# A change to a kernel

A Trainium2 kernel in Tile for eight cores. Each change is traced through the code before it is run; then its result is given, and at the end why.

## The inputs

From the reference program:

~~~python
D_MODEL = 2048
BATCH = 1
SEQ = 512
DEPTH = 1
D_MIX = D_MODEL
ROPE_THETA = 10000.0
RMS_EPS = 1e-6
NEG_INF = -1e30
TINY = 1e-30
Q_BLOCK = 128
WIDTH_A = D_MIX // 2
HEAD_DIM_A = 128
N_HEADS_A = WIDTH_A // HEAD_DIM_A
N_KV_A = 2
GROUP_A = N_HEADS_A // N_KV_A
KV_A = N_KV_A * HEAD_DIM_A
CMP_BLOCK = 32
CMP_STRIDE = 16
CMP_HIDDEN = 256
SEL_BLOCK = 64
SEL_TOPK = 16
SEL_Q_CHUNK = 32
WIN_A = 512
FORCE_SCORE = 1e4
WIDTH_B = D_MIX - WIDTH_A
HEAD_DIM_B = 64
N_HEADS_B = WIDTH_B // HEAD_DIM_B
N_KV_B = 2
GROUP_B = N_HEADS_B // N_KV_B
KV_B = N_KV_B * HEAD_DIM_B
WIN_B = 128
IN_SIZES = (WIDTH_A, KV_A, KV_A, KV_A, KV_A, KV_A, KV_A, WIDTH_A, 3 * N_HEADS_A,
            WIDTH_B, KV_B, KV_B, WIDTH_B)
D_IN = 2 * WIDTH_A + 6 * KV_A + 3 * N_HEADS_A + 2 * WIDTH_B + 2 * KV_B
kernel_name = 'nsa_swa_sink_hybrid_block'
_drawn_inputs = setup_float32
def setup_float32(seed: int = 0) -> dict:
    key = jax.random.key(0)
    ks = jax.random.split(key, 12)
    def nrm(k, shape, scale):
        return jax.random.normal(k, shape, jnp.float32) * scale
    flat_in = CMP_BLOCK * HEAD_DIM_A
    return {
        'x': nrm(ks[0], (BATCH, SEQ, D_MODEL), 1.0),
        'w_in': nrm(ks[1], (DEPTH, D_MODEL, D_IN), D_MODEL ** -0.5),
        'cmp_k_w1': nrm(ks[2], (DEPTH, flat_in, CMP_HIDDEN), flat_in ** -0.5),
        'cmp_k_w2': nrm(ks[3], (DEPTH, CMP_HIDDEN, HEAD_DIM_A), CMP_HIDDEN ** -0.5),
        'cmp_v_w1': nrm(ks[4], (DEPTH, flat_in, CMP_HIDDEN), flat_in ** -0.5),
        'cmp_v_w2': nrm(ks[5], (DEPTH, CMP_HIDDEN, HEAD_DIM_A), CMP_HIDDEN ** -0.5),
        'cmp_k_pos': nrm(ks[6], (DEPTH, CMP_BLOCK, HEAD_DIM_A), 0.1),
        'cmp_v_pos': nrm(ks[7], (DEPTH, CMP_BLOCK, HEAD_DIM_A), 0.1),
        'sinks': nrm(ks[8], (DEPTH, N_HEADS_B), 1.0),
        'w_out': nrm(ks[9], (DEPTH, D_MIX, D_MODEL), D_MIX ** -0.5),
        'norm_g': 1.0 + nrm(ks[10], (DEPTH, D_MODEL), 0.01),
        'final_g': 1.0 + nrm(ks[11], (D_MODEL,), 0.01),
    }
def setup_float32(seed=0):
    import zlib
    import numpy as np
    out = dict(_drawn_inputs(seed))
    spreads = {}
    factors = {'cmp_k_w1': 2.782,
     'cmp_k_w2': 2.803,
     'cmp_k_pos': 8.0,
     'cmp_v_pos': 12.824,
     'sinks': 36.586,
     'norm_g': 8.0,
     'final_g': 33.758}
    for name, (base, spread) in spreads.items():
        noise = np.random.default_rng([zlib.crc32(name.encode()), seed]).standard_normal(out[name].shape)
        drawn = base * np.exp(spread * noise) if base else spread * noise
        out[name] = __import__('jax').numpy.asarray(drawn.astype(out[name].dtype))
    for name, factor in factors.items():
        out[name] = (out[name] * factor).astype(out[name].dtype)
    return out
def setup_inputs():
    return {k: jnp.asarray(v).astype(jnp.bfloat16) for k, v in setup_float32(0).items()}
~~~

## The kernel

This version passes the check below.

~~~python
import contextlib
import numpy as np
import concourse.bass as bass
from concourse import mybir
from concourse.libnrt import PhysicalAddress, get_dma_mask_from_physical, logical_to_physical_core_id
bf = mybir.dt.bfloat16
fh = mybir.dt.float16
f32 = mybir.dt.float32
AF = mybir.ActivationFunctionType
OP = mybir.AluOpType
AX = mybir.AxisListType
RG = [list(range(8))]
NEG = -1e30
def input_shard_spec():
    a = ("core_a", "core_b", "hbm")
    return {
        "cmp_k_w1": (None, a, None),
        "cmp_v_w1": (None, a, None),
        "cmp_k_pos": (None, a, None),
        "cmp_v_pos": (None, a, None),
        "sinks": (None, ("core_a", "core_b")),
        "w_out": (None, None, a),
        "final_g": (a,),
    }
def _tables():
    import ml_dtypes
    tok = np.stack([np.r_[np.arange(0, 128), np.arange(384, 512)],
                    np.r_[np.arange(128, 256), np.arange(256, 384)]])
    inv128 = 10000.0 ** (-np.arange(0, 128, 2) / 128)
    inv64 = 10000.0 ** (-np.arange(0, 64, 2) / 64)
    a128 = np.concatenate([inv128, inv128])[:, None]
    a64 = np.concatenate([inv64] * 4)[:, None]
    tq = np.zeros((2, 128, 4, 256), np.float32)
    for th in range(2):
        t = tok[th][None, :]
        tq[th, :, 0] = np.cos(a128 * t)
        tq[th, :, 1] = np.sin(a128 * t)
        tq[th, :, 2] = np.cos(a64 * t)
        tq[th, :, 3] = np.sin(a64 * t)
    ab = np.zeros((8, 128, 2), np.float32)
    ab[:, :, 0] = 1.0
    ab[2:4, :, 0] = 0.0
    ab[2:4, :, 1] = 1.0
    tkb = np.zeros((8, 128, 2, 2, 32), np.float32)
    tkb[:, :, 0] = 1.0
    for th in range(2):
        for s in range(2):
            t = tok[th][s * 128:(s + 1) * 128][:, None]
            tkb[6 + th, :, 0, s] = np.cos(t * inv64[None])
            tkb[6 + th, :, 1, s] = np.sin(t * inv64[None])
    q, k = np.arange(128)[:, None], np.arange(128)[None]
    tu = np.concatenate([np.where(k <= q, 0, NEG), np.where(k > q, 0, NEG)], 1)
    cm = np.zeros((2, 128, 66), np.float32)
    for th in range(2):
        for s in range(2):
            c = np.arange(32)[None]
            ok = (c * 16 + 31 <= tok[th][s * 128:(s + 1) * 128][:, None]) & (c < 31)
            cm[th, :, s * 32:(s + 1) * 32] = np.where(ok, 0, NEG)
            cm[th, :, 64 + s] = ok.any(1)
    p128 = np.zeros((128, 128), np.float32)
    p64 = np.zeros((128, 128), np.float32)
    for m in range(128):
        if m < 64:
            p128[m + 64, m] = -1
        else:
            p128[m - 64, m] = 1
        if m % 64 < 32:
            p64[m + 32, m] = -1
        else:
            p64[m - 32, m] = 1
    cb = np.concatenate([np.eye(128), p128, p64], 1).astype(np.float16)
    b16 = ml_dtypes.bfloat16
    return (tq.reshape(2, 128, 1024).astype(np.float16), ab, tkb.reshape(8, 128, 128).astype(np.float16), tu.astype(b16), cm.astype(b16), cb)
def kernel(tc, ins, outs):
    nc = tc.nc
    out = outs[0][0].rearrange("(n p) d -> n p d", p=128)
    x = ins["x"][0]
    w_in = ins["w_in"][0]
    tq_d, ab_d, tkb_d, tu_d, cm_d, cb_d = [nc.inline_tensor(a, name="ct%d" % n) for n, a in enumerate(_tables())]
    sp, pe, dve, act, pool = nc.sync, nc.tensor, nc.vector, nc.scalar, nc.gpsimd
    pid = sp.partition_id()
    ci = pid // 2
    th = pid % 2
    vpid = dve.partition_id()
    vg = vpid // 4
    vth = vpid % 2
    ppid = pe.partition_id()
    pg_ = ppid // 4
    pth = ppid % 2
    qpid = pool.partition_id()
    qth = qpid % 2
    Dep, Cls, Rsn = mybir.DependencyInfo, mybir.DependencyClass, mybir.DependencyReason
    def nosync(a, b):
        return
    def after(a, b):
        tc.add_manual_dep(a.ins, b.ins.name, Dep(Cls.Sync, Rsn.DATA), reason="gate")
    ET = mybir.EngineType
    with tc.sbuf_pool(name="sb", bufs=1) as sb, tc.sbuf_pool(name="wk", bufs=2) as wk, \
            tc.psum_pool(name="ps", bufs=2) as ps, contextlib.ExitStack() as stack, \
            tc.manual_schedule(engines={ET.PE, ET.DVE, ET.Activation, ET.SP, ET.Pool}):
        def mm_bank(shape, dt=f32):
            return ps.tile(shape, dt, name="mm", tag="mm", bufs=2)
        def ss_bank(shape, dt=f32):
            return ps.tile(shape, dt, name="ss", tag="ss", bufs=3)
        def tt_bank():
            return ps.tile([128, 8, 128], fh, name="tt", tag="tt", bufs=1)
        cexp = sb.tile([128, 2], f32, name="cexp")
        dve.memset(cexp[:], -0.5)
        ep = sb.tile([128, 2, 8], f32, name="ep")
        dve.memset(ep[:, 0], 1e-6 / 4)
        dve.memset(ep[:, 1], 1e-6 / 8)
        junk = sb.tile([128, 8], f32, name="junk")
        cb = sb.tile([128, 384], fh, name="cb")
        act.dma_start(out=cb[:], in_=cb_d[:, :])
        act.activation(junk[:, 0:2], cexp[:], AF.Tanh)
        gr = sb.tile([24, 128], bf, name="gr")
        act.dma_start(out=gr[0:16], in_=ins["norm_g"][0].rearrange("(k p) -> k p", p=128))
        act.dma_start(out=gr[16:20], in_=ins["cmp_k_pos"][0])
        act.dma_start(out=gr[20:24], in_=ins["cmp_v_pos"][0])
        idh, pm128, pm64 = cb[:, 0:128], cb[:, 128:256], cb[:, 256:384]
        xt = sb.tile([128, 2, 2048], bf, name="xt")
        xrow = x.rearrange("(n p) d -> n p d", p=128)
        for s in range(2):
            tile_i = th if s == 0 else 3 - th
            for hf in range(2):
                sp.dma_start(out=xt[:, s, hf * 1024:(hf + 1) * 1024],
                             in_=xrow[bass.ds(tile_i, 1), :, hf * 1024:(hf + 1) * 1024].rearrange("n p d -> p (n d)"))
        w4 = w_in.rearrange("(k p) n -> p k n", p=128)
        def load_w(name, col, parts=1, gate=None):
            t = sb.tile([128, 16, 256], bf, name=name, tag="w", bufs=5)
            n = 16 // parts
            for q in range(parts):
                load_part(t, col, q * n, (q + 1) * n, gate if q == 0 else None)
            return t
        def load_part(t, col, k0, k1, gate):
            d = sp.dma_start(out=t[:, k0:k1], in_=w4[:, k0:k1, bass.ds(col, 256)])
            if gate is not None:
                after(d, gate)
        i2 = pid // 4
        i3 = pid // 6
        wkk = load_w("wkk", ci * 256 + i3 * 256 + 1024, 2)
        wv = load_w("wv", ci * 512 + i2 * 652 + i3 * 652 + 1792, 2)
        tq = sb.tile([128, 4, 256], fh, name="tq")
        tqv = tq_d.rearrange("v p f -> p v f")[:, bass.ds(th, 1), :].rearrange("p v (a b) -> p (v a) b", a=4)
        sp.dma_start(out=tq[:, 0:2], in_=tqv[:, 0:2])
        ab = sb.tile([128, 2], f32, name="ab")
        sp.dma_start(out=ab[:], in_=ab_d.rearrange("v p f -> p v f")[:, bass.ds(pid, 1), :].rearrange("p v f -> p (v f)"))
        tkb = sb.tile([128, 2, 2, 32], fh, name="tkb")
        sp.dma_start(out=tkb[:], in_=tkb_d.rearrange("v p f -> p v f")[:, bass.ds(pid, 1), :].rearrange("p v (a b c) -> p (v a) b c", a=2, b=2))
        wqa = load_w("wqa", ci * 256, 2)
        w1 = sb.tile([128, 2, 4, 256], bf, name="w1")
        for kv, n in enumerate(("cmp_k_w1", "cmp_v_w1")):
            sp.dma_start(out=w1[:, kv], in_=ins[n][0].rearrange("(l d) h -> d l h", d=128))
        vr = sb.tile([128, 8, 2, 128], fh, name="vr")
        kr = sb.tile([128, 8, 512], fh, name="kr")
        hr = sb.tile([128, 8, 128], fh, name="hr")
        yr = [sb.tile([128, 8, 256], bf, name="yr0"), sb.tile([128, 8, 512], bf, name="yr1")]
        yb0 = sb.tile([128, 8, 256], bf, name="yb0")
        er = [sb.tile([128, 8, 129], f32, name="er%d" % t) for t in range(4)]
        cc = stack.enter_context(tc.collective(replica_groups=RG, shared_outs=[t[:] for t in (kr, vr, hr, *yr, yb0, *er)], sems=10))
        nsem = iter(cc.sems)
        def exchange(dst_ap, src_ap, dst, a2a=False):
            sem = next(nsem)
            if a2a:
                n = cc.remote_dma_broadcast_einops(dst_ap, src_ap, remote_sem=sem, rearrange="R p S f -> S p R f")
            else:
                n = cc.remote_dma_broadcast_einops(dst_ap, src_ap, remote_sem=sem, repeat="R p f -> S p R f")
            cc.wait_inc(sem, n, acquire=[dst[:]])
        wz_ = sb.tile([128, 512], fh, name="wz_")
        dve.memset(wz_[:], 0)
        KB = sb.tile([128, 2, 4, 128], fh, name="KB")
        VB = sb.tile([128, 2, 2, 2, 128], fh, name="VB")
        Pc = sb.tile([128, 4, 128], fh, name="Pc")
        hsv = sb.tile([128, 2, 128], fh, name="hsv")
        KC = sb.tile([128, 2, 2, 528], fh, name="KC")
        mk = sb.tile([128, 6, 128], bf, name="mk")
        pool.memset(KB[:], 0)
        pool.memset(VB[:], 0)
        pool.memset(Pc[:], 0)
        pool.memset(hsv[:], 0)
        pool.memset(mk[:, 1], NEG)
        pool.memset(mk[:, 2], 0)
        wrm = ps.tile([128, 512], f32, name="oA", tag="oA", bufs=1)
        def warm(n):
            for _ in range(n):
                pe.matmul(wrm[:], wz_[:, 0:128], wz_[:], start=True, stop=True)
        pe.matmul(wrm[:, 0:128], wz_[:, 0:128], wz_[:, bass.ds(pth * 128, 128)], start=True, stop=True)
        pe.matmul(wrm[:, 0:128], wz_[:, 0:128], wz_[:, bass.ds(pg_ * 128, 128)], start=True, stop=True)
        warm(6)
        ssq = sb.tile([128, 2, 4], f32, name="ssq")
        rst = sb.tile([128, 2], f32, name="rst")
        hT = sb.tile([128, 16, 2, 128], fh, name="hT")
        gf = sb.tile([128, 24], f32, name="gf")
        pg = ss_bank([128, 24])
        pe.matmul(pg[:], gr[:], idh[0:24, 0:24], start=True, stop=True)
        warm(6)
        def jn():
            return wk.tile([128, 1024], bf, name="jn", bufs=3)
        def msq(s):
            ms = wk.tile([128, 1], f32, name="ms")
            dve.scalar_tensor_tensor(junk[:, 4 * s:4 * s + 4], ssq[:, s], 1.0 / 2048, ep[:, 0, 0:4], OP.mult, OP.add, accum_out=ms[:])
            pool.tensor_tensor(rst[:, s:s + 1], ms[:], cexp[:, 0:1], OP.pow)
        def diag(s):
            dg = wk.tile([128, 128], fh, name="dg")
            pool.tensor_scalar(dg[:], idh, rst[:, s:s + 1], None, OP.mult)
            dgs.append(dg)
        dgs = []
        tu = sb.tile([128, 256], bf, name="tu")
        act.dma_start(out=tu[:], in_=tu_d[:, :])
        dve.tensor_copy(junk[:, 2:4], wz_[:, bass.ds(vpid // 6, 2)])
        dve.tensor_copy(junk[:, 2:4], wz_[:, bass.ds(vg + vpid % 4, 2)])
        pool.tensor_copy(junk[:, 4:6], wz_[:, bass.ds(qth, 2)])
        def sqd(s, a, b, j):
            dve.scalar_tensor_tensor(jn()[:, 0:b - a], xt[:, s, a:b], 1.0, xt[:, s, a:b], OP.mult, OP.mult, accum_out=ssq[:, s, j:j + 1])
        def sqa(s, a, b, j):
            act.activation(jn()[:, 0:b - a], xt[:, s, a:b], AF.Square, accum_out=ssq[:, s, j:j + 1])
        dve.memset(ssq[:], 0)
        sqd(0, 0, 512, 0)
        sqa(0, 512, 1024, 1)
        sqd(0, 1024, 1536, 2)
        sqa(0, 1536, 2048, 3)
        msq(0)
        diag(0)
        dve.tensor_copy(gf[:], pg[:])
        sqd(1, 0, 512, 0)
        sqa(1, 512, 1024, 1)
        sqd(1, 1024, 1536, 2)
        sqa(1, 1536, 2048, 3)
        msq(1)
        diag(1)
        def tgroup(s, q, on_dve):
            p = (mm_bank if q == 1 - s else ss_bank)([128, 4, 128])
            for k in range(4):
                kk = q * 4 + k
                pe.matmul(p[:, k], xt[:, s, kk * 128:(kk + 1) * 128], dgs[s][:], start=True, stop=True)
            if on_dve:
                dve.tensor_tensor(hT[:, q * 4:q * 4 + 4, s], p[:], gf[:, q * 4:q * 4 + 4].unsqueeze(2).to_broadcast([128, 4, 128]), OP.mult)
            else:
                for k in range(4):
                    kk = q * 4 + k
                    act.activation(hT[:, kk, s], p[:, k], AF.Copy, scale=gf[:, kk:kk + 1])
        def kpart(st, k0, k1):
            for c in range(2):
                for k in range(k0, k1):
                    pe.matmul(pk[:, c, st * 128:st * 128 + 128], wkk[:, k, c * 128:(c + 1) * 128], hT[:, k, st], start=(k == 0 and c == 0 and st == 0), stop=(k == 15 and c == 1 and st == 1))
        tgroup(0, 0, True)
        tgroup(0, 1, False)
        tgroup(0, 2, True)
        tgroup(0, 3, False)
        pk = mm_bank([128, 2, 256])
        kpart(0, 0, 4)
        tgroup(1, 0, True)
        tgroup(1, 1, True)
        kpart(0, 4, 8)
        tgroup(1, 2, True)
        tgroup(1, 3, False)
        kpart(1, 0, 4)
        kpart(0, 8, 16)
        kpart(1, 4, 16)
        pool.tensor_copy(mk[:, 0], tu[:, 0:128])
        pool.tensor_copy(mk[:, 3], tu[:, 0:128])
        pool.tensor_copy(mk[:, 4], tu[:, 128:256])
        pool.tensor_copy(mk[:, 5], tu[:, 0:128])
        for t in range(4):
            pool.memset(er[t][:], 0)
        def unit_chunk(p, w, c, k0, k1, last=None):
            m = None
            for k in range(k0, k1):
                m = pe.matmul(p[:, c], w[:, k, c * 128:(c + 1) * 128], hT[:, k].rearrange("p s t -> p (s t)"), start=(k == 0), stop=(k == 15))
                if k == 0 and last is not None:
                    nosync(m, last)
            return m
        def unit(w):
            p = mm_bank([128, 2, 256])
            unit_chunk(p, w, 1, 0, 16, unit_chunk(p, w, 0, 0, 16))
            return p
        def rope_raw(p, scale, cos, sin):
            raw = wk.tile([128, 512], fh, name="raw")
            act.activation(raw[:], p[:].rearrange("p c t -> p (c t)"), AF.Copy, scale=scale)
            rv = raw[:].rearrange("p (c t) -> p c t", c=2)
            t1 = wk.tile([128, 2, 256], fh, name="t1")
            t2 = wk.tile([128, 2, 256], fh, name="t2")
            dve.tensor_tensor(t1[:], rv, cos.unsqueeze(1).to_broadcast([128, 2, 256]), OP.mult)
            dve.tensor_tensor(t2[:], rv, sin.unsqueeze(1).to_broadcast([128, 2, 256]), OP.mult)
            return t1, t2
        def rope_rot(t, pm, dst):
            pr = ss_bank([128, 512])
            pe.matmul(pr[:], idh, t[0][:].rearrange("p c t -> p (c t)"), start=True, stop=False)
            pe.matmul(pr[:], pm, t[1][:].rearrange("p c t -> p (c t)"), start=False, stop=True)
            return act.copy(dst[:].rearrange("p c t -> p (c t)"), pr[:])
        mineV = sb.tile([128, 2, 4, 2, 128], fh, name="mineV")
        mineK = sb.tile([128, 2, 256], fh, name="mineK")
        tk = sb.tile([128, 2, 256], fh, name="tk")
        dve.tensor_scalar(tk[:, 0], tq[:, 0], ab[:, 0:1], ab[:, 1:2], OP.mult, OP.add)
        dve.tensor_scalar(tk[:, 1], tq[:, 1], ab[:, 0:1], None, OP.mult)
        rt = rope_raw(pk, 1.0, tk[:, 0], tk[:, 1])
        pv = mm_bank([128, 2, 256])
        def vslot(s, k0, k1, last):
            for k in range(k0, k1):
                m = pe.matmul(pv[:, s], hT[:, k, s], wv[:, k], start=(k == 0), stop=(k == 15))
                if k == 0 and last is not None:
                    nosync(m, last)
            return m
        vslot(0, 0, 10, None)
        gK = rope_rot(rt, pm128, mineK)
        exchange(kr[:], mineK[:].rearrange("p a b -> p (a b)"), kr)
        wqb = sb.tile([128, 16, 256], bf, name="wqb", tag="w", bufs=5)
        load_part(wqb, ci * 256 + 3608, 0, 4, gK)
        load_part(wqb, ci * 256 + 3608, 4, 8, None)
        lv = vslot(0, 10, 16, None)
        vslot(1, 0, 16, lv)
        pv4 = pv[:].rearrange("p s (b d) -> p s b d", d=64)
        pvc = pv[:, :, 0:128].rearrange("p s (c d) -> p s c d", d=32)
        mvf = mineV[:, :, 0].rearrange("p g s (a d) -> p s g a d", d=64)
        tc_ = sb.tile([128, 2, 4, 32], f32, name="tc_")
        ts_ = sb.tile([128, 2, 4, 32], f32, name="ts_")
        rb = sb.tile([128, 2, 6, 32], fh, name="rb")
        dve.tensor_tensor(tc_[:], pvc, tkb[:, 0].unsqueeze(2).to_broadcast([128, 2, 4, 32]), OP.mult)
        dve.tensor_tensor(ts_[:], pvc, tkb[:, 1].unsqueeze(2).to_broadcast([128, 2, 4, 32]), OP.mult)
        act.copy(mvf[:, :, 1, 1], pv4[:, :, 3])
        act.copy(rb[:, :, 4:6].rearrange("p s c d -> p s (c d)"), pv4[:, :, 2])
        vf = vpid // 6
        rbf = rb[:].rearrange("p s c d -> p s (c d)")
        dve.tensor_tensor(rb[:, :, 0:4:2], tc_[:, :, 0:4:2], ts_[:, :, 1:4:2], OP.subtract)
        dve.tensor_tensor(rb[:, :, 1:4:2], tc_[:, :, 1:4:2], ts_[:, :, 0:4:2], OP.add)
        act.copy(mvf[:, :, 0, 0], rb[:, :, 0:2].rearrange("p s c d -> p s (c d)"))
        dve.tensor_copy(mvf[:, :, 0, 1], rbf[:, :, bass.ds(vf * 64 + 64, 64)])
        dve.tensor_copy(mvf[:, :, 1, 0], rbf[:, :, bass.ds(128 - vf * 64, 64)])
        mv8 = mineV[:].rearrange("p g j s f -> p g j (s f)")
        gV = dve.tensor_copy(mv8[:, :, 1:4], mv8[:, :, 0:1].to_broadcast([128, 2, 3, 256]))
        exchange(vr[:].rearrange("p r s f -> p r (s f)"), mv8.rearrange("p g j f -> p (g j) f"), vr, True)
        load_part(wqb, ci * 256 + 3608, 8, 12, gV)
        load_part(wqb, ci * 256 + 3608, 12, 16, None)
        sp.dma_start(out=tq[:, 2:4], in_=tqv[:, 2:4])
        snk = sb.tile([128, 4], bf, name="snk")
        sp.dma_start(out=snk[:], in_=ins["sinks"][0:1, :].to_broadcast([128, 4]))
        cm = sb.tile([128, 66], bf, name="cm")
        sp.dma_start(out=cm[:], in_=cm_d.rearrange("v p f -> p v f")[:, bass.ds(th, 1), :].rearrange("p v f -> p (v f)"))
        w2 = sb.tile([128, 2, 2, 128], bf, name="w2")
        for kv, n in enumerate(("cmp_k_w2", "cmp_v_w2")):
            sp.dma_start(out=w2[:, kv], in_=ins[n][0].rearrange("(t p) d -> p t d", p=128))
        krv = kr[:].rearrange("p (i h) f -> p i h f", h=2)
        KCt = KC[:, :, :, 0:512].rearrange("p i g (t x) -> p i g t x", x=128)
        tsl = [slice(0, 4, 3), slice(1, 3)]
        mlr = sb.tile([128, 2, 4, 2, 32], fh, name="mlr")
        for kv in range(2):
            dve.tensor_copy(mlr[:, kv, :, :, 31], gf[:, 16 + 4 * kv:20 + 4 * kv].unsqueeze(2).to_broadcast([128, 4, 2]))
        for kv in range(2):
            for h in range(2):
                dve.tensor_copy(KCt[:, kv, :, tsl[h]], krv[:, kv, h].rearrange("p (g s x) -> p g s x", g=2, s=2))
        for kv in range(2):
            for g in range(2):
                src = KC[:, kv, g, bass.ds(vpid * 4, 496)].rearrange("p (c l) -> p l c", l=16)[:, 0:4]
                dve.tensor_copy(mlr[:, kv, :, g, 0:31], src)
        SA, SB = 128 ** -0.5, 0.125
        qa = sb.tile([128, 2, 256], fh, name="qa")
        pq = unit(wqa)
        rt = rope_raw(pq, SA, tq[:, 0], tq[:, 1])
        ph = ss_bank([128, 4, 64])
        for kv in range(2):
            for ht in range(2):
                for l in range(4):
                    pe.matmul(ph[:, kv * 2 + ht], w1[:, kv, l, ht * 128:(ht + 1) * 128], mlr[:, kv, l].rearrange("p a b -> p (a b)"), start=(l == 0), stop=(l == 3))
        mineH = sb.tile([128, 2, 4, 128], fh, name="mineH")
        for g in range(2):
            gH = act.copy(mineH[:, g].rearrange("p j (a b) -> p j a b", b=32), ph[:, :, g * 32:g * 32 + 32].unsqueeze(1).to_broadcast([128, 4, 4, 32]))
        exchange(hr[:], mineH[:].rearrange("p g j f -> p (g j) f"), hr, True)
        qb = sb.tile([128, 2, 256], fh, name="qb")
        pqb = mm_bank([128, 2, 256])
        unit_chunk(pqb, wqb, 0, 0, 6)
        rope_rot(rt, pm128, qa)
        unit_chunk(pqb, wqb, 0, 6, 16)
        wza = load_w("wza", ci * 256 + 2560, gate=gH)
        wzb = load_w("wzb", ci * 256 + 4888)
        wo = sb.tile([128, 16, 256], bf, name="wo", tag="w", bufs=5)
        sp.dma_start(out=wo[:], in_=ins["w_out"][0].rearrange("(k p) n -> p k n", p=128))
        xres = sb.tile([128, 4, 256], bf, name="xres")
        sp.dma_start(out=xres[:], in_=x.rearrange("(n p) d -> p n d", p=128)[:, :, bass.ds(pid * 256, 256)])
        fg = sb.tile([128, 256], bf, name="fg")
        sp.dma_start(out=fg[:], in_=ins["final_g"][None, :].to_broadcast([128, 256]))
        nm = sb.tile([128, 2, 2, 2], f32, name="nm")
        sums = sb.tile([128, 2, 2, 2], f32, name="sums")
        sc = sb.tile([128, 2, 2, 2], f32, name="sc")
        PA = [sb.tile([128, 2, 2, 256], fh, name="PA0"), sb.tile([128, 2, 2, 512], fh, name="PA1")]
        qsl = [slice(0, 128), slice(128, 256)]
        krg = kr[:].rearrange("p r f -> p (r f)")
        mkf = mk[:].rearrange("p a b -> p (a b)")
        sp1 = {}
        def s1a(h, br, alt=False):
            p = ps.tile([128, 4, 128], f32, name="s4", tag="oA", bufs=1) if alt else ss_bank([128, 4, 128])
            sp1[h, br] = p
            pe.matmul(p[:].rearrange("p (r s) x -> p r (s x)", r=2), qa[:, h, qsl[1]], kr[:, 4 + 2 * br:6 + 2 * br, bass.ds(pg_ * 256, 256)], start=True, stop=False)
            pe.matmul(p[:, 1], idh, mkf[:, bass.ds(pth * 128, 128)], start=False, stop=False)
            pe.matmul(p[:, 3], idh, mkf[:, bass.ds(pth * 128 + 256, 128)], start=False, stop=True)
            dve.tensor_reduce(nm[:, 1, h, br:br + 1], p[:].rearrange("p a b -> p (a b)"), AX.X, OP.max, negate=True)
        def e1a(h, br):
            act.activation(PA[1][:, h, br], sp1[h, br][:].rearrange("p a b -> p (a b)"), AF.Exp, bias=nm[:, 1, h, br:br + 1], accum_out=sums[:, 1, h, br:br + 1])
        def s0a(h):
            p = ss_bank([128, 2, 256])
            last = None
            for br in range(2):
                m = pe.matmul(p[:, br].rearrange("p (r x) -> p r x", r=2), qa[:, h, qsl[0]], kr[:, 4 + 2 * br:6 + 2 * br, bass.ds(pg_ * 256, 128)], start=True, stop=False)
                if last is not None:
                    nosync(m, last)
                last = pe.matmul(p[:, br], idh, mkf[:, bass.ds(pth * 256, 256)], start=False, stop=True)
            dve.tensor_reduce(nm[:, 0, h], p[:], AX.X, OP.max, negate=True)
            for br in range(2):
                act.activation(PA[0][:, h, br], p[:, br], AF.Exp, bias=nm[:, 0, h, br:br + 1], accum_out=sums[:, 0, h, br:br + 1])
        PB = [sb.tile([128, 4, 256], fh, name="PB%d" % s) for s in range(2)]
        nmb = sb.tile([128, 2, 4], f32, name="nmb")
        smb = sb.tile([128, 2, 4], f32, name="smb")
        es = sb.tile([128, 2, 4], f32, name="es")
        KBf = KB[:].rearrange("p e a b -> p e (a b)")
        spb = {}
        def sB(s, pr_):
            pb = ss_bank([128, 2, 256])
            for e in range(2):
                if s == 0:
                    pe.matmul(pb[:, e].rearrange("p (r x) -> p r x", r=2), qb[:, pr_, qsl[0]], KB[:, e, 0:4:2], start=True, stop=False)
                    pe.matmul(pb[:, e], idh, mkf[:, bass.ds(pth * 512, 256)], start=False, stop=True)
                else:
                    pe.matmul(pb[:, e, 0:128], qb[:, pr_, qsl[1]], KBf[:, e, bass.ds(pth * 128 + 128, 128)], start=True, stop=False)
                    pe.matmul(pb[:, e, 128:256], qb[:, pr_, qsl[1]], KB[:, e, 3], start=False, stop=False)
                    pe.matmul(pb[:, e], idh, mkf[:, bass.ds(pth * 128 + 384, 256)], start=False, stop=True)
            hs = slice(2 * pr_, 2 * pr_ + 2)
            dve.tensor_reduce(nmb[:, s, hs], pb[:], AX.X, OP.max, negate=True)
            dve.tensor_tensor(nmb[:, s, hs], nmb[:, s, hs], nsk[:, hs], OP.min)
            spb[s, pr_] = pb
        def eB(s, pr_):
            for e in range(2):
                hh = 2 * pr_ + e
                act.activation(PB[s][:, hh], spb[s, pr_][:, e], AF.Exp, bias=nmb[:, s, hh:hh + 1], accum_out=smb[:, s, hh:hh + 1])
        def sB_sink(s):
            dve.tensor_tensor(es[:, s], nmb[:, s], nsk[:], OP.subtract)
            act.activation(es[:, s], es[:, s], AF.Exp)
        def p_mini_a(s, h):
            dve.tensor_scalar(sc[:, s, h], sums[:, s, h], 1e-30, None, OP.max)
            dve.reciprocal(sc[:, s, h], sc[:, s, h])
            dve.tensor_tensor(sc[:, s, h], sc[:, s, h], gth[:, s, h, 1:3], OP.mult)
        def p_scale_a(s, h, e=dve):
            p_mini_a(s, h)
            for br in range(2):
                e.tensor_scalar(PA[s][:, h, br], PA[s][:, h, br], sc[:, s, h, br:br + 1], None, OP.mult)
        def p_scale_b(s):
            dve.tensor_tensor(smb[:, s], smb[:, s], es[:, s], OP.add)
            dve.reciprocal(smb[:, s], smb[:, s])
            for hh in range(4):
                dve.tensor_scalar(PB[s][:, hh], PB[s][:, hh], smb[:, s, hh:hh + 1], 0.5, OP.mult, OP.mult)
        PAT = [sb.tile([128, 8, 128], fh, name="PAT0"), sb.tile([128, 2, 8, 128], fh, name="PAT1")]
        PBT = [sb.tile([128, 8, 128], fh, name="PBT%d" % s) for s in range(2)]
        PcT = sb.tile([128, 4, 128], fh, name="PcT")
        def t1a(h, eng):
            pt = tt_bank()
            for br in range(2):
                for b in range(4):
                    pe.transpose(pt[:, br * 4 + b], PA[1][:, h, br, b * 128:(b + 1) * 128], idh)
            eng(PAT[1][:, h], pt[:])
        def t0a(eng):
            pt = tt_bank()
            for h in range(2):
                for br in range(2):
                    for b in range(2):
                        pe.transpose(pt[:, h * 4 + br * 2 + b], PA[0][:, h, br, b * 128:(b + 1) * 128], idh)
            eng(PAT[0][:], pt[:])
        def tB(s, eng):
            pt = tt_bank()
            for hh in range(4):
                for b in range(2):
                    pe.transpose(pt[:, hh * 2 + b], PB[s][:, hh, b * 128:(b + 1) * 128], idh)
            eng(PBT[s][:], pt[:])
        o = [None, None]
        def pvA(s, h):
            prs = []
            for br in range(2):
                for b in range(4 if s else 2):
                    prs.append((vr[:, 2 * br + b // 2, b % 2] if s else vr[:, 2 * br + b, 0], PAT[1][:, h, br * 4 + b] if s else PAT[0][:, h * 4 + br * 2 + b]))
            prs.append((vc[:], PcT[:, s * 2 + h]))
            for j, (l, r) in enumerate(prs):
                pe.matmul(o[s][:, h], l, r, start=(j == 0), stop=(j == len(prs) - 1))
        def pvB(s, pr_):
            for j in range(4):
                pe.matmul((o[s] if s else ob0)[:, 2 + pr_], VB[:, j // 2, s, j % 2], PBT[s][:, (2 * pr_ + j // 2) * 2 + j % 2], start=(j == 0), stop=(j == 3))
        pz = [None, None]
        zs = [sb.tile([128, 4, 128], bf, name="zs%d" % s) for s in range(2)]
        def zc(s, c):
            if c == 0:
                pz[s] = [mm_bank([128, 4, 128])] * 4
            if s == 0 and c == 2:
                pz[s] = pz[s][:2] + [mm_bank([128, 4, 128])] * 2
            w = wza if c < 2 else wzb
            for k in range(16):
                pe.matmul(pz[s][c][:, c], w[:, k, (c % 2) * 128:(c % 2) * 128 + 128], hT[:, k, s], start=(k == 0), stop=(k == 15))
        tzs = {}
        def zmul(s, c0, c1):
            dve.scalar_tensor_tensor(zs[s][:, c0:c1], tzs[s][:, c0:c1], 1.0, pz[s][c0][:, c0:c1], OP.add, OP.mult)
        def zfin(s, c0, c1, mul=True):
            tz = tzs[s] = wk.tile([128, 4, 128], f32, name="tz", bufs=2)
            act.activation(tz[:, c0:c1], pz[s][c0][:, c0:c1], AF.Tanh, scale=0.5)
            if mul:
                zmul(s, c0, c1)
        y = [sb.tile([128, 4, 128], bf, name="y%d" % s) for s in range(2)]
        def ymul(s, c0, c1, dst):
            dve.tensor_tensor(y[s][:, c0:c1], (o[s] if s or c0 == 0 else ob0)[:, c0:c1], zs[s][:, c0:c1], OP.mult)
            exchange(dst[:], y[s][:, c0:c1].rearrange("p a b -> p (a b)"), dst)
        gt = sb.tile([128, 2, 2, 3], f32, name="gt")
        vrf = vr[:].rearrange("p r s f -> p (r s f)")
        for s in range(2):
            dve.tensor_copy(gt[:, s].rearrange("p a b -> p (a b)"), vrf[:, bass.ds((vpid % 2) * 256 + ((vpid % 4) // 2) * 6 - vg * 116 + (1024 + 116 + s * 128), 6)])
        kbr = sb.tile([128, 4, 2, 64], fh, name="kbr")
        dve.tensor_copy(kbr[:], vr[:, 6:8].rearrange("p r s f -> p (r s) f")[:, :, 0:64].unsqueeze(2).to_broadcast([128, 4, 2, 64]))
        gth = sb.tile([128, 2, 2, 3], f32, name="gth")
        act.activation(gth[:], gt[:], AF.Tanh, scale=0.5)
        nsk = sb.tile([128, 4], f32, name="nsk")
        pool.tensor_scalar(nsk[:], snk[:], -1.0, None, OP.mult)
        pool.tensor_scalar(gth[:], gth[:], 1.0, 0.25, OP.add, OP.mult)
        pool.tensor_tensor(gth[:, :, :, 0], gth[:, :, :, 0], cm[:, 64:66].unsqueeze(2).to_broadcast([128, 2, 2]), OP.mult)
        h4 = sb.tile([128, 6, 128], f32, name="h4")
        hsum = sb.tile([128, 4, 32], f32, name="hsum")
        hb = sb.tile([128, 4, 32], f32, name="hb")
        pool.tensor_tensor(h4[:, 0:4], hr[:, 0:4], hr[:, 4:8], OP.add)
        pool.tensor_tensor(h4[:, 4:6], h4[:, 0:2], h4[:, 2:4], OP.add)
        pool.tensor_tensor(hsum[:].rearrange("p a b -> p (a b)"), h4[:, 4], h4[:, 5], OP.add)
        pool.tensor_tensor(hb[:], hsum[:], hsum[:, :, 31:32].to_broadcast([128, 4, 32]), OP.add)
        s1a(0, 0)
        e1a(0, 0)
        s1a(0, 1)
        e1a(0, 1)
        unit_chunk(pqb, wqb, 1, 0, 8)
        s1a(1, 0)
        e1a(1, 0)
        p_scale_a(1, 0)
        unit_chunk(pqb, wqb, 1, 8, 16)
        s1a(1, 1, True)
        rt = rope_raw(pqb, SB, tq[:, 2], tq[:, 3])
        pkb = tt_bank()
        for t in range(4):
            pe.transpose(pkb[:, t], kbr[:, t].rearrange("p a b -> p (a b)"), idh)
        act.copy(KB[0:64, 0], pkb[0:64, 0:4])
        dve.tensor_copy(KB[64:128, 1], pkb[64:128, 0:4])
        e1a(1, 1)
        htn = sb.tile([128, 4, 32], f32, name="htn")
        act.activation(htn[:], hb[:], AF.Tanh, scale=0.5)
        hsk = sb.tile([128, 2, 32], fh, name="hsk")
        pool.tensor_scalar(htn[:], htn[:], 0.5, 0.5, OP.mult, OP.add)
        pool.tensor_tensor(hsk[:], htn[:, 0:2], hb[:, 0:2], OP.mult)
        pool.tensor_tensor(hsv[:, :, 0:31], htn[:, 2:4, 0:31], hb[:, 2:4, 0:31], OP.mult)
        for e in range(2):
            pool.tensor_copy(VB[:, e, 0, :, e * 64:e * 64 + 64], vr[:, 6:8, 0, 64:128])
            pool.tensor_copy(VB[:, e, 1, 0, e * 64:e * 64 + 64], vrf[:, bass.ds(qth * 128 + (6 * 256 + 128 + 64), 64)])
            pool.tensor_copy(VB[:, e, 1, 1, e * 64:e * 64 + 64], vr[:, 7, 1, 64:128])
        zc(1, 0)
        t1a(0, dve.tensor_copy)
        rope_rot(rt, pm64, qb)
        p_scale_a(1, 1)
        zc(1, 1)
        sB(1, 0)
        sB(1, 1)
        t1a(1, dve.tensor_copy)
        pkc = ps.tile([128, 160], f32, name="pkc", tag="oB", bufs=1)
        for ht in range(2):
            pe.matmul(pkc[:, 0:32], w2[:, 0, ht], hsk[:, ht], start=(ht == 0), stop=(ht == 1))
        for ht in range(2):
            pe.matmul(pkc[:, 32:160], hsv[:, ht], w2[:, 1, ht], start=(ht == 0), stop=(ht == 1))
        kvc = sb.tile([128, 160], fh, name="kvc")
        eB(1, 0)
        act.copy(kvc[:], pkc[:])
        kc, vc = kvc[:, 0:32], kvc[:, 32:160]
        eB(1, 1)
        sB_sink(1)
        s0a(0)
        p_scale_b(1)
        zc(1, 2)
        pcs = ps.tile([128, 4, 32], f32, name="pcs", tag="oA", bufs=1)
        for s in range(2):
            for h in range(2):
                pe.matmul(pcs[:, s * 2 + h], qa[:, h, qsl[s]], kc[:], start=True, stop=False)
                pe.matmul(pcs[:, s * 2 + h], idh, cm[:, s * 32:s * 32 + 32], start=False, stop=True)
        nmc = sb.tile([128, 4], f32, name="nmc")
        smc = sb.tile([128, 4], f32, name="smc")
        dve.tensor_reduce(nmc[:], pcs[:], AX.X, OP.max, negate=True)
        for j in range(4):
            act.activation(Pc[:, j, 0:32], pcs[:, j], AF.Exp, bias=nmc[:, j:j + 1], accum_out=smc[:, j:j + 1])
        s0a(1)
        zc(1, 3)
        p_scale_a(0, 0, pool)
        tB(1, dve.tensor_copy)
        zfin(1, 0, 4, False)
        dve.tensor_scalar(smc[:], smc[:], 1e-30, None, OP.max)
        dve.reciprocal(smc[:], smc[:])
        dve.tensor_tensor(smc[:], smc[:], gth[:, :, :, 0].rearrange("p a b -> p (a b)"), OP.mult)
        dve.tensor_tensor(Pc[:, :, 0:32], Pc[:, :, 0:32], smc[:].unsqueeze(2).to_broadcast([128, 4, 32]), OP.mult)
        sB(0, 0)
        zc(0, 0)
        o[1] = ps.tile([128, 4, 128], f32, name="o1", tag="oA", bufs=1)
        o[0] = ps.tile([128, 4, 128], f32, name="o0", tag="oB", bufs=1)
        pt = tt_bank()
        for j in range(4):
            pe.transpose(pt[:, j], Pc[:, j], idh)
        dve.tensor_copy(PcT[:], pt[:, 0:4])
        eB(0, 0)
        sB(0, 1)
        eB(0, 1)
        sB_sink(0)
        pvB(1, 0)
        pvB(1, 1)
        pvA(1, 0)
        pvA(1, 1)
        zmul(1, 0, 4)
        ymul(1, 0, 4, yr[1])
        p_scale_a(0, 1)
        p_scale_b(0)
        zc(0, 1)
        zfin(0, 0, 2, False)
        zc(0, 2)
        t0a(act.copy)
        zc(0, 3)
        tB(0, dve.tensor_copy)
        zmul(0, 0, 2)
        zfin(0, 2, 4)
        ob0 = ps.tile([128, 4, 128], f32, name="ob0", tag="oA", bufs=1)
        pvA(0, 0)
        pvA(0, 1)
        ymul(0, 0, 2, yr[0])
        pvB(0, 0)
        pvB(0, 1)
        ymul(0, 2, 4, yb0)
        me = sb.tile([128, 4, 258], bf, name="me")
        def res(t, p):
            pe.matmul(p[:], idh, xres[:, t], start=True, stop=False)
        def fin_mine(t, p):
            jk = wk.tile([128, 256], bf, name="jk", bufs=2)
            act.activation(jk[:], p[:], AF.Square, accum_out=me[:, t, 256:258].bitcast(f32))
            return dve.tensor_tensor(me[:, t, 0:256], p[:], fg[:], OP.mult)
        def gather0(t):
            sem = next(nsem)
            for arm in tc.SwitchCoreId([ET.Pool], n=256):
                r, base = arm.logical % 8, arm.logical - arm.logical % 8
                par = arm.node_id_4 & 1
                phys = [logical_to_physical_core_id(base + q, par, trn_type="TRN2") for q in range(8)]
                masks = [get_dma_mask_from_physical(q, phys[0]) for q in phys]
                pa = PhysicalAddress.from_phys(phys[0], node_id=arm.node_id_4)
                cc.remote_dma(er[t][:, r], me[:, t].bitcast(f32), remote_sem=sem, pid=pa.pnc, routing_id=pa.rid, dma_engine_mask=masks[r])
                if r == 0:
                    cc.wait_inc(sem, sum(bin(m).count("1") for m in masks), acquire=[er[t][:]])
        frs, obs = {}, {}
        def fin_a(t):
            fs = wk.tile([128, 1], f32, name="fs")
            jf = wk.tile([128, 8], f32, name="jf")
            dve.scalar_tensor_tensor(jf[:], er[t][:, :, 128], 1.0 / 2048, ep[:, 1], OP.mult, OP.add, accum_out=fs[:])
            fr = frs[t] = sb.tile([128, 1], f32, name="fr%d" % t)
            pool.tensor_tensor(fr[:], fs[:], cexp[:, 0:1], OP.pow)
        def fin_b(t):
            ob = obs[t] = wk.tile([128, 8, 256], bf, name="ob", bufs=3)
            dve.tensor_scalar(ob[:], er[t][:, :, 0:128].bitcast(bf), frs[t][:], None, OP.mult)
        def fin_c(t, gate=None):
            d = sp.dma_start(out=out[t], in_=obs[t][:].rearrange("p r f -> p (r f)"))
            if gate is not None:
                after(d, gate)
        def oproj1(t):
            t_h = 0 if t == 3 else 1
            p = (ss_bank if t == 3 else mm_bank)([128, 256])
            res(t, p)
            for j in range(16):
                c, i = j // 4, j % 4
                kk = 2 * i + c if c < 2 else 8 + 2 * i + c - 2
                pe.matmul(p[:], yr[1][:, 2 * i + t_h, c * 128:c * 128 + 128], wo[:, kk], start=False, stop=(j == 15))
            fin_mine(t, p)
        def oproj0(t, n):
            if n == 0:
                p0[t] = ss_bank([128, 256])
                res(t, p0[t])
            for j in range(8):
                c, i = j // 4, j % 4
                pe.matmul(p0[t][:], (yb0 if n else yr[0])[:, 2 * i + t, c * 128:c * 128 + 128], wo[:, n * 8 + 2 * i + c],
                          start=False, stop=(n == 1 and j == 7))
            return fin_mine(t, p0[t]) if n else None
        p0 = {}
        oproj1(3)
        gather0(3)
        oproj1(2)
        gather0(2)
        oproj0(0, 0)
        fin_a(3)
        m0 = oproj0(0, 1)
        gather0(0)
        fin_b(3)
        fin_c(3, m0)
        fin_a(2)
        oproj0(1, 0)
        fin_b(2)
        m1 = oproj0(1, 1)
        gather0(1)
        fin_c(2, m1)
        for t in range(2):
            fin_a(t)
            fin_b(t)
            fin_c(t)
~~~

## The check

Each version is built for the chip and then run in the instruction-level simulator with its race detector on. The run must end, and the outputs must be finite and agree with the reference within bounds. A version can fail by a data race, a semaphore race, a deadlock, NaN or inf, wrong values, a read of memory that it has not written, or a refusal by the build. The simulator fills memory that was never written with NaN and refuses most reads of bytes that still belong to an earlier tile. Tile gives a tile its slot at its first write; tiles of one tag take their slots in the order in which the code first writes them, while other ready work may be reordered; a deadlock over slots is found when the kernel is built.

## Change 1, to the kernel above

~~~diff
--- before.py
+++ after.py
@@ -174,12 +174,15 @@
         hsv = sb.tile([128, 2, 128], fh, name="hsv")
         KC = sb.tile([128, 2, 2, 528], fh, name="KC")
         mk = sb.tile([128, 6, 128], bf, name="mk")
+        mk1 = sb.tile([128, 4, 128], bf, name="mk1")
+        mk0 = sb.tile([128, 3, 256], bf, name="mk0")
         pool.memset(KB[:], 0)
         pool.memset(VB[:], 0)
         pool.memset(Pc[:], 0)
         pool.memset(hsv[:], 0)
         pool.memset(mk[:, 1], NEG)
         pool.memset(mk[:, 2], 0)
+        pool.memset(mk1[:], 0)
         wrm = ps.tile([128, 512], f32, name="oA", tag="oA", bufs=1)
         def warm(n):
             for _ in range(n):
@@ -261,6 +264,12 @@
         pool.tensor_copy(mk[:, 3], tu[:, 0:128])
         pool.tensor_copy(mk[:, 4], tu[:, 128:256])
         pool.tensor_copy(mk[:, 5], tu[:, 0:128])
+        mkf = mk[:].rearrange("p a b -> p (a b)")
+        pool.tensor_copy(mk1[:, 1], mkf[:, bass.ds(qth * 128, 128)])
+        pool.tensor_copy(mk1[:, 3], mkf[:, bass.ds(qth * 128 + 256, 128)])
+        pool.tensor_copy(mk0[:, 0], mkf[:, bass.ds(qth * 256, 256)])
+        pool.tensor_copy(mk0[:, 1], mkf[:, bass.ds(qth * 512, 256)])
+        pool.tensor_copy(mk0[:, 2], mkf[:, bass.ds(qth * 128 + 384, 256)])
         for t in range(4):
             pool.memset(er[t][:], 0)
         def unit_chunk(p, w, c, k0, k1, last=None):
@@ -384,28 +393,24 @@
         PA = [sb.tile([128, 2, 2, 256], fh, name="PA0"), sb.tile([128, 2, 2, 512], fh, name="PA1")]
         qsl = [slice(0, 128), slice(128, 256)]
         krg = kr[:].rearrange("p r f -> p (r f)")
-        mkf = mk[:].rearrange("p a b -> p (a b)")
         sp1 = {}
-        def s1a(h, br, alt=False):
-            p = ps.tile([128, 4, 128], f32, name="s4", tag="oA", bufs=1) if alt else ss_bank([128, 4, 128])
-            sp1[h, br] = p
-            pe.matmul(p[:].rearrange("p (r s) x -> p r (s x)", r=2), qa[:, h, qsl[1]], kr[:, 4 + 2 * br:6 + 2 * br, bass.ds(pg_ * 256, 256)], start=True, stop=False)
-            pe.matmul(p[:, 1], idh, mkf[:, bass.ds(pth * 128, 128)], start=False, stop=False)
-            pe.matmul(p[:, 3], idh, mkf[:, bass.ds(pth * 128 + 256, 128)], start=False, stop=True)
-            dve.tensor_reduce(nm[:, 1, h, br:br + 1], p[:].rearrange("p a b -> p (a b)"), AX.X, OP.max, negate=True)
+        def neg_masked(p, mask, init, acc):
+            t = wk.tile([128, 512], f32, name="st", bufs=5)[:, 0:p.shape[-1]]
+            dve.tensor_tensor_reduce(out=t, in0=p, in1=mask, scale=-1.0, scalar=init, op0=OP.add, op1=OP.min, accum_out=acc)
+            return t
+        def s1a(h, br):
+            p = ss_bank([128, 4, 128])
+            pe.matmul(p[:].rearrange("p (r s) x -> p r (s x)", r=2), qa[:, h, qsl[1]], kr[:, 4 + 2 * br:6 + 2 * br, bass.ds(pg_ * 256, 256)], start=True, stop=True)
+            sp1[h, br] = neg_masked(p[:].rearrange("p a b -> p (a b)"), mk1[:].rearrange("p a b -> p (a b)"), 3e38, nm[:, 1, h, br:br + 1])
         def e1a(h, br):
-            act.activation(PA[1][:, h, br], sp1[h, br][:].rearrange("p a b -> p (a b)"), AF.Exp, bias=nm[:, 1, h, br:br + 1], accum_out=sums[:, 1, h, br:br + 1])
+            act.activation(PA[1][:, h, br], sp1[h, br], AF.Exp, bias=nm[:, 1, h, br:br + 1], scale=-1.0, accum_out=sums[:, 1, h, br:br + 1])
         def s0a(h):
             p = ss_bank([128, 2, 256])
-            last = None
             for br in range(2):
-                m = pe.matmul(p[:, br].rearrange("p (r x) -> p r x", r=2), qa[:, h, qsl[0]], kr[:, 4 + 2 * br:6 + 2 * br, bass.ds(pg_ * 256, 128)], start=True, stop=False)
-                if last is not None:
-                    nosync(m, last)
-                last = pe.matmul(p[:, br], idh, mkf[:, bass.ds(pth * 256, 256)], start=False, stop=True)
-            dve.tensor_reduce(nm[:, 0, h], p[:], AX.X, OP.max, negate=True)
+                pe.matmul(p[:, br].rearrange("p (r x) -> p r x", r=2), qa[:, h, qsl[0]], kr[:, 4 + 2 * br:6 + 2 * br, bass.ds(pg_ * 256, 128)], start=True, stop=True)
+            ts = [neg_masked(p[:, br], mk0[:, 0], 3e38, nm[:, 0, h, br:br + 1]) for br in range(2)]
             for br in range(2):
-                act.activation(PA[0][:, h, br], p[:, br], AF.Exp, bias=nm[:, 0, h, br:br + 1], accum_out=sums[:, 0, h, br:br + 1])
+                act.activation(PA[0][:, h, br], ts[br], AF.Exp, bias=nm[:, 0, h, br:br + 1], scale=-1.0, accum_out=sums[:, 0, h, br:br + 1])
         PB = [sb.tile([128, 4, 256], fh, name="PB%d" % s) for s in range(2)]
         nmb = sb.tile([128, 2, 4], f32, name="nmb")
         smb = sb.tile([128, 2, 4], f32, name="smb")
@@ -415,21 +420,19 @@
         def sB(s, pr_):
             pb = ss_bank([128, 2, 256])
             for e in range(2):
+                hh = 2 * pr_ + e
                 if s == 0:
-                    pe.matmul(pb[:, e].rearrange("p (r x) -> p r x", r=2), qb[:, pr_, qsl[0]], KB[:, e, 0:4:2], start=True, stop=False)
-                    pe.matmul(pb[:, e], idh, mkf[:, bass.ds(pth * 512, 256)], start=False, stop=True)
+                    pe.matmul(pb[:, e].rearrange("p (r x) -> p r x", r=2), qb[:, pr_, qsl[0]], KB[:, e, 0:4:2], start=True, stop=True)
                 else:
-                    pe.matmul(pb[:, e, 0:128], qb[:, pr_, qsl[1]], KBf[:, e, bass.ds(pth * 128 + 128, 128)], start=True, stop=False)
-                    pe.matmul(pb[:, e, 128:256], qb[:, pr_, qsl[1]], KB[:, e, 3], start=False, stop=False)
-                    pe.matmul(pb[:, e], idh, mkf[:, bass.ds(pth * 128 + 384, 256)], start=False, stop=True)
-            hs = slice(2 * pr_, 2 * pr_ + 2)
-            dve.tensor_reduce(nmb[:, s, hs], pb[:], AX.X, OP.max, negate=True)
-            dve.tensor_tensor(nmb[:, s, hs], nmb[:, s, hs], nsk[:, hs], OP.min)
-            spb[s, pr_] = pb
+                    pe.matmul(pb[:, e, 0:128], qb[:, pr_, qsl[1]], KBf[:, e, bass.ds(pth * 128 + 128, 128)], start=True, stop=True)
+                    pe.matmul(pb[:, e, 128:256], qb[:, pr_, qsl[1]], KB[:, e, 3], start=True, stop=True)
+            for e in range(2):
+                hh = 2 * pr_ + e
+                spb[s, hh] = neg_masked(pb[:, e], mk0[:, 1 + s], nsk[:, hh:hh + 1], nmb[:, s, hh:hh + 1])
         def eB(s, pr_):
             for e in range(2):
                 hh = 2 * pr_ + e
-                act.activation(PB[s][:, hh], spb[s, pr_][:, e], AF.Exp, bias=nmb[:, s, hh:hh + 1], accum_out=smb[:, s, hh:hh + 1])
+                act.activation(PB[s][:, hh], spb[s, hh], AF.Exp, bias=nmb[:, s, hh:hh + 1], scale=-1.0, accum_out=smb[:, s, hh:hh + 1])
         def sB_sink(s):
             dve.tensor_tensor(es[:, s], nmb[:, s], nsk[:], OP.subtract)
             act.activation(es[:, s], es[:, s], AF.Exp)
@@ -530,7 +533,7 @@
         e1a(1, 0)
         p_scale_a(1, 0)
         unit_chunk(pqb, wqb, 1, 8, 16)
-        s1a(1, 1, True)
+        s1a(1, 1)
         rt = rope_raw(pqb, SB, tq[:, 2], tq[:, 3])
         pkb = tt_bank()
         for t in range(4):
@@ -681,14 +684,14 @@
         gather0(2)
         oproj0(0, 0)
         fin_a(3)
+        fin_b(3)
         m0 = oproj0(0, 1)
         gather0(0)
-        fin_b(3)
         fin_c(3, m0)
         fin_a(2)
         oproj0(1, 0)
+        m1 = oproj0(1, 1)
         fin_b(2)
-        m1 = oproj0(1, 1)
         gather0(1)
         fin_c(2, m1)
         for t in range(2):
~~~

### Trace

1. Hunks in order.
 - New SBUF tiles `mk1` [128,4,128] bf16 and `mk0` [128,3,256] bf16, with a Pool memset of `mk1`.
 - `mkf` moves up; five Pool copies with offsets from `qth` fill `mk1[:, 1]`, `mk1[:, 3]` and `mk0[:, 0:3]`.
 - `s1a`, `e1a` and `s0a`: mask matmuls go; `neg_masked` writes an f32 tile "st" (pool `wk`, bufs=5); Exp reads it with `scale=-1.0`. The `alt` tile on PSUM tag oA goes.
 - `sB` and `eB`: the same treatment, with `nsk` as the initial value of the minimum; `spb` is keyed by head.
 - `s1a(1, 1)` takes tag ss.
 - `fin_b(3)` moves ahead of `oproj0(0, 1)`; `fin_b(2)` moves behind it for tile 1.

2. Masks: are the copied windows the old ones? The old matmuls used offsets `pth*128`, `pth*128+256`, `pth*256`, `pth*512` and `pth*128+384`. The copies use the same with `qth`, also partition id mod 2. The largest end is 512+256=768, the width of `mk`. Blocks 0 to 5 of `mk` are all written on Pool above the copies. Each copy stays within its partitions, so each Q7 core reads only what it wrote. `mk1` blocks 0 and 2 come from `pool.memset(mk1[:], 0)`. All bytes that are read have a writer.

3. Arithmetic of `neg_masked`: with scale -1, t = -(p + mask) and acc = min(init, min t) = min(init, -max). With 3e38 this is the old negated maximum; with `nsk` it is the old `OP.min` result. Exp(-t + acc) equals exp(p + mask - max). A masked element gives t near 1e30, then exp of about -1e30, which is 0. No infinity arises, since 1e30 is inside f32. This reading rests on the operand names; the Trainium skill does not state this builder's signature.

4. Operand legality: in0 is PSUM f32, in1 SBUF bf16, out SBUF f32. That is one PSUM tensor input, the VectorE limit, and pointer scalars do not count towards it. `p` for `s1a` is [128,512], matching the flattened `mk1`; for `s0a` and `sB` it is [128,256], matching `mk0[:, i]` and the slice `[:, 0:256]`. `nsk` is written on Pool before the first `sB` call. Shapes and dtypes raise nothing.

5. PSUM bits: in `sB(1, .)` four matmuls with `start=True` share one bank. Could a later start destroy an earlier quarter? The Trainium skill's PSUM page says the flag clears written-bits, not data, and no matmul now accumulates afterwards into those columns. The four columns ranges 0:128 and 128:256 for e=0,1 are disjoint, so the DVE reads finished values. `s0a` has two such halves, with the same conclusion.

6. "st" slots, could five deadlock? First writes in order: `s1a(0,0)` slot 0, (0,1) slot 1, (1,0) slot 2, (1,1) slot 3. `sB(1,0)` takes 4 and 0; slot 0's reader `e1a(0, 0)` was issued long before. `sB(1,1)` takes 1 and 2, read by `e1a(0, 1)` and `e1a(1, 0)`, also earlier. `s0a(0)` takes 3 and 4, whose readers `e1a(1, 1)` and `eB(1, 0)` precede it. `s0a(1)` takes 0 and 1; `sB(0,0)` takes 2 and 3; `sB(0,1)` takes 4 and 0, after `eB(1,0)`, `eB(1,1)`, `s0a(0)` and `s0a(1)` Exps. Every reuse waits on ACT work earlier in the code, so no cycle forms. PSUM tags stay mm 2, ss 3, tt 1, oA 1, oB 1 = 8 banks; ss tiles now free after the DVE read.

7. Tail: `fin_b(3)` on DVE waits for `fr`, made on Pool by `fin_a(3)`, before `gather0(0)` in both versions. The data it needs comes from `gather0(3)`, issued by all cores earlier and not dependent on tile 0. `fin_c(3, m0)` still follows `fin_b`. "ob" has 3 slots for four tiles; the fourth waits for the store of tile 3, which is issued already. No loop.

8. Space: growth is `mk1` 1024 + `mk0` 1536 + "st" 5×2048=10240, together 12800 bytes per partition. Nothing in SBUF is removed. The base in bytes, padded to 32:
 - through `tkb`: small constants 1152, `xt` 8192, tag w 5×8192=40960, `tq` 2048, `ab`/`tkb` 288: 52640;
 - `w1` 4096, `vr` 4096, `kr` 8192, `hr` 2048, `yr`/`yb0` 16384, `er` 16512: 103968;
 - `wz_` 1024, `KB`/`VB` 4096, `Pc` 1024, `hsv` 512, `KC` 4224, `mk` 1536: 116384;
 - `ssq`/`rst` 64, `hT` 8192, `gf` 96, `tu` 512, `mineV` 4096, `mineK`/`tk` 2048, `tc_`/`ts_`/`rb` 2816: 134208;
 - `snk`/`cm` 192, `w2`/`mlr` 2048, `qa`/`qb`/`mineH` 4096, `xres`/`fg` 2560, `nm`/`sums`/`sc` 96: 143200;
 - `PA` 6144, `PB` 4096, its statistics 96, `PAT` 6144, `PBT` 4096, `PcT` 1024, `zs`/`y` 4096: 168896;
 - `gt`/`gth`/`nsk` 160, `kbr` 1024, `h4`/`hsum`/`hb`/`htn` 4608, `hsk`/`kvc` 448, `me` 2080, `fr` 128: 177344.
 Pool `wk`: `jn` 6144, `dg` 512, `raw`/`t1`/`t2` 6144, `tz` 4096, `jk` 1024, `ob` 12288, `ms`/`fs`/`jf` 192: 30400.

9. The base total is 207744 bytes (202.9 KiB). The SBUF page of the Trainium skill gives 224 KiB active and about 208 KiB usable, 212992 bytes, after the descriptor scratch. The passing kernel fits with 5248 bytes spare. With 12800 added the demand is 220544, over by 7552 bytes. Could slots overlap in time? All the `sb` tiles have separate names and tags, so they own separate slots, and both pools stay open for the whole kernel. The excess survives without the padding allowance, which is only a few hundred bytes.

10. Weighing: values, masks, written-bits, slot order and tail all close. The one fault is the SBUF sum, met at build before anything runs. The residual doubt is whether the full 16 KiB scratch is withheld here; at 224 KiB the version would fit and probably pass. The forecast is a refusal for space.

Verdict before the run: the build refuses it (chance of passing: 36 in 100).

### Result

The version was refused by the build.

~~~text
ValueError: Not enough space for pool "wk" with 39.6875 kb per partition, max_allocated=0 in MemoryType.SB. There was 32.09375 kb per partition left
Pool allocated at kernel.py:108
~~~

## Trying a fix

Steps 8 and 9 found this fault. The 39.6875 kb is their 30400 plus 10240 bytes for `wk`; 32.09375 kb is 32864, so 7776 are missing. A repair must place "st" in dead slots: `jn` slots also hold 2048 bytes and end with the squares.

~~~diff
--- before.py
+++ after.py
@@ -199,5 +199,5 @@
         warm(6)
         def jn():
-            return wk.tile([128, 1024], bf, name="jn", bufs=3)
+            return wk.tile([128, 1024], bf, name="jn", tag="jn", bufs=4)
         def msq(s):
             ms = wk.tile([128, 1], f32, name="ms")
@@ -396,5 +396,5 @@
         sp1 = {}
         def neg_masked(p, mask, init, acc):
-            t = wk.tile([128, 512], f32, name="st", bufs=5)[:, 0:p.shape[-1]]
+            t = wk.tile([128, 512], f32, name="st", tag="jn", bufs=4)[:, 0:p.shape[-1]]
             dve.tensor_tensor_reduce(out=t, in0=p, in1=mask, scale=-1.0, scalar=init, op0=OP.add, op1=OP.min, accum_out=acc)
             return t
~~~

`wk` falls to 30400 + 2048 = 32448 bytes, 416 below the 32864 left. Four slots are enough: `sB(1, 0)` and `sB(1, 1)` hold four tiles before `eB(1, 0)`, and every earlier Exp precedes them in the code. Elsewhere at most two are live before their Exps. The remaining risk is a fault hidden by the refusal, chiefly what `tensor_tensor_reduce` does with `scale` and `scalar`, which no run has yet shown. Chance of passing: 80 in 100.

The patched version passed the check.

The run shows that the pools now fit and that four slots suffice for `st`; whether fewer would do was not tried, and it was not run on a chip. The patch cures the fault and keeps the whole change, giving up one of five `st` slots and sharing the other four with `jn`. "A repair must place "st" in dead slots" is too strong: freeing the missing bytes anywhere in either pool would satisfy the space rule.

## Why change 1 failed

The deciding rule, that each pool must fit in what the others leave per partition, comes from the message; the approximate ceiling of 208 KiB is the one that step 9 uses. Before the change no such rule was broken: the masks were added in PSUM, so no SBUF copy of the scores existed, and "wk" had 5024 bytes spare.

On a chip. The build refuses this version, so no program exists and nothing reaches a chip.

The trace in hindsight. The forecast was right. Steps 8 and 9 decided it, and the recounted 30400 and 12800 hold. False in step 8: its list leaves out `nmc` and `smc`, two [128, 4] f32 tiles of 32 bytes each after padding, so "sb" is 177408 in the passing kernel, not 177344; the totals 207744 and 220544 in step 9 are 64 too low for the same reason. Also false in step 9: "All the `sb` tiles have separate names and tags"; the weight tiles share tag "w", as step 8 itself counts. False in step 9 as well: "over by 7552 bytes", where the message gives 7776, and "5248 bytes spare", which was 5024. Of the 224-byte difference, 64 is the omitted pair; the other 160 means that 212832 bytes were available to the two pools, not 212992, and what holds the 160 is not printed. The refusal bears on step 10's doubt: about 16 KiB is withheld here. Step 3 rested on operand names for `tensor_tensor_reduce`; the patched version keeps that call and passes the check, which supports the reading in the simulator.

To carry over. When a change adds a multi-buffered scratch tag to a kernel that nearly fills SBUF, sum both pools in bytes per partition, each tag as size times `bufs`, against about 208 KiB. Look also at whether the scratch could share an idle tag, whose slots take the size of its largest tile, and count how many of its tiles are live at once.
